# A change to a kernel

A Trainium2 kernel in raw Bass. Each change is traced through the code before it is run; then its result is given, and at the end why.

## The inputs

From the reference program:

~~~python
D_MODEL = 1024
BATCH = 1
SEQ = 128
DEPTH = 2
DEC_BATCH = 1
DEC_SEQ = 512
PAST_LEN = 256
GRID_W = 64
Q_BLOCK = 128
ROPE_THETA = 10000.0
EPS = 1e-6
N_MOD = 6
HEAD_DIM = 64
MIX_W = D_MODEL
MLA_HEADS = 6
MLA_NOPE = 32
MLA_ROPE = 32
MLA_V = 64
KV_RANK = 128
GQA_HEADS = 6
GQA_KV_HEADS = 2
GQA_GROUP = GQA_HEADS // GQA_KV_HEADS
DIFF_HEADS = 4
DIFF_QK = 32
DIFF_V = 64
MLA_W = MLA_HEADS * MLA_V
GQA_W = GQA_HEADS * HEAD_DIM
DIFF_W = DIFF_HEADS * DIFF_V
IN_SIZES = (MLA_HEADS * (MLA_NOPE + MLA_ROPE), KV_RANK, MLA_ROPE,
            GQA_HEADS * HEAD_DIM, GQA_KV_HEADS * HEAD_DIM, GQA_KV_HEADS * HEAD_DIM,
            DIFF_HEADS * 2 * DIFF_QK, DIFF_HEADS * 2 * DIFF_QK, DIFF_HEADS * DIFF_V)
IN_COLS = sum(IN_SIZES)
N_GROUPS = 4
EXPERTS_PER_GROUP = 4
N_EXPERTS = N_GROUPS * EXPERTS_PER_GROUP
TOP_K = 2
D_FF_EXPERT = 256
kernel_name = 'hybrid_diffusion_prefix_trunk_step'
~~~

The reference program's inputs, by name, type and shape:

~~~text
x_prompt: float32 [1, 128, 1024]
x_sample: float32 [1, 512, 1024]
c: float32 [1, 1024]
cache_mla_ckv: float32 [1, 2, 256, 128]
cache_mla_krope: float32 [1, 2, 256, 32]
cache_gqa_k: float32 [1, 2, 256, 2, 64]
cache_gqa_v: float32 [1, 2, 256, 2, 64]
cache_diff_k: float32 [1, 2, 256, 4, 2, 32]
cache_diff_v: float32 [1, 2, 256, 4, 64]
c_ctx: float32 [1024]
norm1_g: float32 [2, 1024]
norm2_g: float32 [2, 1024]
w_mod: float32 [2, 1024, 6144]
b_mod: float32 [2, 6144]
w_in: float32 [2, 1024, 1952]
mla_kv_norm_g: float32 [2, 128]
mla_w_uk: float32 [2, 128, 6, 32]
mla_w_uv: float32 [2, 128, 6, 64]
gqa_q_norm_g: float32 [2, 64]
gqa_k_norm_g: float32 [2, 64]
diff_lambda: float32 [2, 4, 32]
diff_norm_g: float32 [2, 64]
w_out: float32 [2, 1024, 1024]
moe_w_group: float32 [2, 1024, 4]
moe_b_group: float32 [2, 4]
moe_w_router: float32 [2, 1024, 16]
moe_b_router: float32 [2, 16]
moe_w_gate: float32 [2, 16, 1024, 256]
moe_w_up: float32 [2, 16, 1024, 256]
moe_w_down: float32 [2, 16, 256, 1024]
final_norm_g: float32 [1024]
~~~

## The kernel

This version passes the check below. Parts that the changes do not touch are left out, as marked.

~~~python
from contextlib import ExitStack, nullcontext
import numpy as np
import concourse.bass as bass
from concourse import mybir
F32 = mybir.dt.float32
I32 = mybir.dt.int32
ALU = mybir.AluOpType
ACT = mybir.ActivationFunctionType
AX = mybir.AxisListType
P = 128
D = 1024
KC = D // P
DEPTH = 2
T_CTX, T_LAT, PAST = 128, 512, 256
NT = (T_CTX + T_LAT) // P
EPS = 1e-6
GRID_W = 64
# ... lines 18 to 21 left out
NE, NGRP, EPG = 16, 4, 4
BLK = [(0, 512), (512, 928), (928, 1440), (1440, 1952)]
N_PAIR = 2 * NT * P
HALF = P // 2
N_ET = ((N_PAIR + NE * HALF) // HALF - 1 + 1) // 2
N_HALF = 2 * N_ET
# ... lines 28 to 34 stand in the diff
KCOL = [0, 128, 768, 256, 384, 512, 640]
SEEN = [0, 1, 3, 4, 5, 6]
KEYS = NU * P
N_PR = 10
N_U = 8
# ... lines 40 to 54 left out
RING = 4
N_MOD = 12
MOD_FIRST = 4
LATE = (3, 2, 0, 1)
EVEN_SLOTS = (LATE[0], LATE[2])
def step_tables():
    at = [LATE[x % RING] for x in range(NE)] + [0]
    a, form = [], []
    for x in range(NE):
        odd, even = (x, x + 1) if x % 2 else (x + 1, x)
        a += [at[x], at[odd]]
        form += [2, EVEN_SLOTS.index(LATE[even % RING])]
    out = np.zeros((2, 2, NE), np.float32)
    for k, g in enumerate((a, form)):
# ... lines 69 to 72 left out
def ring_uses():
    uses = [("mod", 0, j, j) for j in range(MOD_FIRST)]
    for l in range(DEPTH):
# ... lines 76 to 78 left out
        if l + 1 < DEPTH:
            uses += [("mod", l + 1, j, LATE[j]) for j in range(MOD_FIRST)]
        uses += [("moe", l, e, LATE[e]) for e in range(RING)]
    return uses
USES = ring_uses()
USE_AT = {u[:3]: g for g, u in enumerate(USES)}
SLOT_AT = {u[:3]: u[3] for u in USES}
USE_BEFORE = [max((h for h in range(g) if USES[h][3] == u[3]), default=None) for g, u in enumerate(USES)]
USE_CUM = [16 * sum({"moe": 0, "out": 4}.get(v[0], 1) for v in USES[:g + 1] if v[3] == u[3])
           for g, u in enumerate(USES)]
def trunk(nc, a, o):
# ... lines 90 to 95 left out
    with ctx:
        def sb(name, cols, dt=F32):
            return ctx.enter_context(nc.sbuf_tensor(name, [P, cols], dt))
        def sem(name):
            return ctx.enter_context(nc.semaphore(name))
        x = sb("x", NT * D)
        hT_region = sb("hT_region", KC * NT * P)
        ring = sb("ring", RING * 4096)
        arena = sb("arena", 6 * KEYS + NU * 768 + NT * D)
# ... lines 105 to 130 left out
        small = sb("small", 160)
# ... lines 132 to 143 left out
        idx = sb("idx", N_ET, I32)
        experts_i = sb("experts_i", EI_USED + 1, I32)
# ... lines 146 to 148 left out
        slot = [ring[:, s * 4096:(s + 1) * 4096] for s in range(RING)]
        kT = arena[:, 0:6 * KEYS].rearrange("p (j n) -> p j n", j=6)
        V0 = 6 * KEYS
        V = arena[:, V0:V0 + NU * 768].rearrange("p (u n) -> p u n", u=NU)
        Q0 = V0 + NU * 768
        q_tok = [arena[:, Q0 + t * D:Q0 + (t + 1) * D] for t in range(NT)]
        gate1c, gate1l = arena[:, 1024:2048], arena[:, 0:1024]
        b2b = arena[:, 2048:4096].rearrange("p (k n) -> p k n", k=2)
        gate2c = qT[:, 0:D]
        gain_f = arena[:, 0:1024]
        gain_b = q_tok[4]
        a2b = arena[:, Q0 + 2 * D:Q0 + 4 * D].rearrange("p (k n) -> p k n", k=2)
        DN0 = 4096
        y_out = [arena[:, 13312 + 1024 * s:13312 + 1024 * (s + 1)] for s in range(2)]
# ... lines 163 to 165 left out
        y_in = [[v[:, 1024 * k:1024 * (k + 1)] for k in range(2)]
                for v in (hT_region[:, 0:2048], hT_region[:, 2048:4096], arena[:, V0 + 4 * 768:V0 + 4 * 768 + 2048],
                          arena[:, Q0 + D:Q0 + 3 * D], arena[:, Q0 + 3 * D:Q0 + 5 * D])]
# ... lines 169 to 171 left out
        pr = [[ring[:, 3 * 4096 + 768 * (2 * s + k):3 * 4096 + 768 * (2 * s + k + 1)] for k in range(2)]
              for s in range(2)] + [[ring[:, 4 * 4096 - 1024:4 * 4096 - 256], q_tok[0][:, 0:768]]]
# ... lines 174 to 186 left out
        ss1, rs1 = small[:, 0:5], small[:, 5:10]
        ss9, rs9 = small[:, 10:19], small[:, 20:29]
        inv9 = small[:, 30:39]
        lam4 = small[:, 86:90]
        lam = small[:, 90:91]
        neglam = small[:, 91:92]
# ... lines 193 to 199 stand in the diff
        two = lane[:, 0:N_HALF:2]
        k_view = [k_tok[:, 640 * s:640 * (s + 1)] for s in range(2)]
        gate2l = modrow[:, 0:D]
        def mod_rows_of(j):
            if j < MOD_FIRST:
# ... lines 205 to 209 left out
            return [v[:, 128 * h:128 * (h + 1)] for v in mod_rows_of(j) for h in range(2)]
        def mod_colsT(l):
            return ps[:, 6, 384:416] if l == 0 else ps[:, 7, 0:32]
        def mod_bank(j):
            return 2 + j % 2 if j < MOD_FIRST else 1 + 2 * (j % 2)
# ... lines 215 to 224 stand in the diff
        s_cond = sem("s_cond")
        s_modbias = sem("s_modbias")
        s_rowout = [sem(f"s_rowout{s}") for s in range(2)]
        s_x0 = sem("s_x0")
        s_rope = sem("s_rope")
# ... lines 230 to 236 left out
        s_hg = [[sem(f"s_hg{l}_{s}") for s in range(2)] for l in range(DEPTH)]
        s_yout = [[sem(f"s_yout{l}_{s}") for s in range(2)] for l in range(DEPTH)]
# ... lines 239 to 301 left out
        experts_ready = sem("experts_ready")
# ... lines 303 to 305 left out
        gu_done = [sem(f"gu_done{l}") for l in range(DEPTH)]
# ... lines 307 to 310 left out
        dn_done = [sem(f"dn_done{l}") for l in range(DEPTH)]
# ... lines 312 to 324 left out
        def row_b(v, n, parts=P):
            return v.unsqueeze(0).to_broadcast([parts, n])
# ... lines 327 to 341 left out
        def y_copy_a(act, l, i):
            with if_used(act, i):
                act.wait_ge(dn_done[l], i + 1)
# ... lines 345 to 350 left out
        def load_tiles_used(eng, l):
            eng.wait_ge(experts_ready, l + 1)
            tiles_used[eng] = eng.value_load(experts_i[0:1, EI_USED:EI_USED + 1], min_val=MIN_ET, max_val=N_ET)
        def if_used(eng, i):
            return eng.If(tiles_used[eng] > i) if i >= MIN_ET else nullcontext()
        def else_inc(eng, i, signal, by, count):
            if i >= MIN_ET:
                with eng.Else():
                    eng.wait_ge(signal, count)
                    eng.sem_inc(signal, by)
        RT = [0]
        def rt(n, base=work):
            v = base[:, RT[0]:RT[0] + n]
            RT[0] += n
            return v
# ... lines 366 to 368 left out
            return v.rearrange("p (t g e) -> p t g e", t=NT, g=NGRP)
        r_gm, r_gs, r_gex, r_gtop = rt(5), rt(20), rt(20), rt(5)
        r_t1, r_t2, r_t3, r_og = rt(20), rt(20), rt(5), rt(20)
        r_sel, r_es, r_m1, r_m2, r_o1, r_o2 = rt(80), rt(20), rt(5), rt(5), rt(20), rt(20)
        r_es2, r_d, r_ex2, r_den = rt(20), rt(5), rt(5), rt(5)
# ... lines 374 to 381 stand in the diff
        tile_hot = hT_region[:, 2048:2048 + 2 * NT * N_ET].rearrange("p (k i) -> p k i", i=N_ET)
        pair_tok = hT_region[:, 2560:2560 + 2 * NT * N_ET].rearrange("p (k i) -> p k i", i=N_ET)
        place_hot = hT_region[:, 3072:3072 + 2 * NT * P].rearrange("p (k n) -> p k n", n=P)
        @block.sync
        def _(sp):
            for k, src in enumerate((a["c_ctx"], a["c"][0])):
                sp.dma_start(cond[:, k * KC:(k + 1) * KC], src.rearrange("(p c) -> p c", c=KC)).then_inc(s_cond, 16)
            def slot_free(g):
                uk, ul, ui, _ = USES[USE_BEFORE[g]]
                if uk == "mod":
                    sp.wait_ge(mod_done, ul * N_MOD + ui + 1)
                elif uk == "in":
                    sp.wait_ge(z_done, ul * 4 * NT + 4 * (NT - 1) + ui + 1)
                    if ui == 3:
                        sp.wait_ge(pv_done, (ul + 1) * NUT)
                elif uk == "out":
                    sp.wait_ge(wo_done, ul * 15 + 3 * (NT - 1) + ui + 1)
                else:
                    sp.wait_ge(gu_done[ul], N_ET)
            def gate_up_weights(l, e, to, landed):
                dst = to.rearrange("p (c k n) -> p c k n", c=KC, k=2)
                for k, name in enumerate(("moe_w_gate", "moe_w_up")):
                    sp.dma_start(dst[:, :, k, :], a[name].rearrange("l e (p c) f -> (l e) p c f", c=KC)[e]
                                 ).then_inc(landed, 16)
# ... lines 406 to 448 stand in the diff
                if kind == "in" and i < 2 and l >= 1:
                    sp.wait_ge(s_yin[i], l * 32)
                if USE_BEFORE[g] is not None:
                    slot_free(g)
                if kind == "out":
                    c0, c1 = WO_COLS[i]
                    wo, dst = a["w_out"][l], to[:, 0:KC * (c1 - c0)].rearrange("p (c n) -> p c n", c=KC)
                    for rows, p0, c_ in ((wo[0:384], 0, 0), (wo[384:576], 0, 3), (wo[576:768], 64, 3),
# ... lines 457 to 459 left out
                        sp.dma_start(dst[p0:p0 + np_, c_:c_ + nc_, :],
                                     rows.rearrange("(c p) n -> p c n", p=np_)[:, :, c0:c1]
                                     ).then_inc(w_landed[at], 16)
                    continue
                name, (c0, c1) = {"mod": ("w_mod", (i * 512, (i + 1) * 512)), "in": ("w_in", BLK[min(i, 3)])}[kind]
                sp.dma_start(to[:, 0:KC * (c1 - c0)].rearrange("p (c n) -> p c n", c=KC),
                             a[name][l].rearrange("(p c) n -> p c n", c=KC)[:, :, c0:c1]
                             ).then_inc(w_landed[at], 16)
        @block.gpsimd
        def _(pool):
# ... lines 470 to 475 left out
            pool.memset(negh, -0.5)
            pool.memset(inv9[:, 0:1], 1.0 / RANK)
            pool.memset(inv9[:, 1:9], 1.0 / 64)
            pool.iota(desc[:], pattern=[[-1, 4]], base=4, channel_multiplier=0,
# ... lines 480 to 494 stand in the diff
                               pattern=[[1, P]], channel_multiplier=-1)
            pool.affine_select(out=lt[:], in_=lt[:], compare_op=ALU.is_gt, fill=0.0, base=0,
                               pattern=[[1, NT], [-1, NT]], channel_multiplier=0)
            pool.drain()
# ... lines 499 to 502 left out
            pool.sem_inc(c_const, 1)
# ... lines 504 to 515 left out
            def small_in(l):
                k2 = k_tok[:].rearrange("p (b n) -> p b n", b=2)
                return [
# ... lines 519 to 531 left out
                    (df_col[0:64, :], a["diff_norm_g"][l].unsqueeze(1)),
                    (df_col[64:128, :], a["diff_norm_g"][l].unsqueeze(1)),
# ... lines 534 to 561 left out
            dma(by_step[0:1, :, :].rearrange("p k n -> p (k n)"),
                a["step_tables"].rearrange("k m e -> (k m e)").unsqueeze(0)).then_inc(s_fill, 16)
# ... lines 564 to 568 left out
            for l in range(DEPTH):
# ... lines 570 to 577 left out
                if l == 0:
                    dma(y_rows[MIN_ET * P:, :].rearrange("(i p) n -> p i n", p=P),
                        x_t[0].unsqueeze(1).to_broadcast([P, N_ET - MIN_ET, D])).then_inc(s_fill, 16)
# ... lines 581 to 636 left out
                for i in range(N_ET):
                    with if_used(pool, i):
# ... lines 639 to 645 left out
                        ).then_inc(s_hg[l][i % 2], 16)
# ... lines 647 to 684 left out
        def _(act):
# ... lines 686 to 694 left out
            def norm1_sums(l, t):
# ... lines 696 to 703 left out
                act.activation(xn[t % 2], x_t[t], ACT.Square, scale=D ** -0.5,
                               accum_out=ss1[:, t:t + 1]).then_inc(ss1_ready, 1)
# ... lines 706 to 725 left out
            def final_sums(t):
                act.wait_ge(x_ready, (DEPTH - 1) * NT + t + 1)
                act.activation(work[:, 1024 * (t % 2):1024 * (t % 2 + 1)], x_t[t], ACT.Square, scale=D ** -0.5,
                               accum_out=ssf[:, t:t + 1]).then_inc(f_ss, 1)
                act.drain()
            for l in range(DEPTH):
# ... lines 732 to 778 left out
                def probs(k, m):
# ... lines 780 to 784 left out
                    act.activation(v, v, ACT.Exp, bias=negm[:, 2 * (k % 3) + m:2 * (k % 3) + m + 1], scale=-1.0,
                                   accum_out=sums[:, c:c + 1]).then_inc(exp_done, 1)
                def probsT(k, b):
                    t, p = divmod(k, N_PR)
                    u = UNIT_OF[p]
                    to = prT[u % 2]
# ... lines 791 to 797 left out
                    else:
                        act.activation(to[:, 512 * b:512 * (b + 1)], ps[:, 4 + b, :], ACT.Copy).then_inc(pt_evac[b], 1)
# ... lines 800 to 823 left out
                def norm2_sums(t):
# ... lines 825 to 828 left out
                    act.activation(h2, x_t[t], ACT.Square, scale=D ** -0.5,
                                   accum_out=ss2[:, t:t + 1]).then_inc(ss2_ready, 1)
# ... lines 831 to 846 left out
                def rows_in(i):
                    with if_used(act, i):
                        act.wait_ge(gt_done[l], i + 1)
                        if i >= 2:
                            act.wait_ge(gu_done[l], i - 1)
                        act.activation(hgT[i % 2][:, 4:8, :], ps[:, 1, :].rearrange("p (c n) -> p c n", c=4),
                                       ACT.Copy).then_inc(gt_evac_a[l], 1)
                def gate_exp(i):
                    with if_used(act, i):
                        act.wait_ge(gu_done[l], i + 1)
# ... lines 857 to 887 left out
        def _(dve):
            tt, ts, stt, cp = dve.tensor_tensor, dve.tensor_scalar, dve.scalar_tensor_tensor, dve.tensor_copy
            red = dve.tensor_reduce
# ... lines 891 to 897 left out
            def final_scale(t):
                dve.wait_ge(s_final, 16)
                dve.wait_ge(f_rs, t + 1)
                stt(x_t[t], x_t[t], rsf[:, t:t + 1], gain_f, ALU.mult, ALU.mult).then_inc(f_out, 1)
# ... lines 902 to 913 left out
            for l in range(DEPTH):
# ... lines 915 to 924 left out
                def norm_x(t):
                    dve.wait_ge(rs1_ready, l * NT + t + 1)
                    ts(xn[t % 2], x_t[t], rs1[:, t:t + 1], None, ALU.mult).then_inc(xn_ready, 1)
# ... lines 928 to 949 left out
                def z_block(t, b):
# ... lines 951 to 1001 left out
                    else:
# ... lines 1003 to 1012 left out
                        dve.sem_inc(k_ready, 1)
# ... lines 1014 to 1036 left out
                red(lam4[:, 0:2], lw, AX.X, ALU.add).then_inc(lam_s, 1)
# ... lines 1038 to 1043 left out
                def query_copy(t):
                    dve.wait_ge(qt_done, l * 2 * NT + 2 * t + 1)
                    cp(qT[:, (t % 2) * D:(t % 2) * D + 512], ps[:, 4, :]).then_inc(qt_evac_d, 1)
                def row_max(k, m):
# ... lines 1048 to 1055 left out
                    ts(o_, i_, -pair_of(p)[4], None, ALU.mult, ALU.min, accum_out=col).then_inc(m_ready, 1)
                def probsT(k):
# ... lines 1058 to 1061 left out
                    cp(prT[u % 2][:, 512:1024], ps[:, 5, :]).then_inc(pt_evac[1], 1)
                def difference(k):
# ... lines 1064 to 1072 left out
                    to = p1
                    if p in (6, 8):
                        to = dbuf if t else dctx
# ... lines 1076 to 1082 left out
                    stt(to, p2, coef[:, 1:2], p1, ALU.mult, ALU.add).then_inc(d_ready, 1)
# ... lines 1084 to 1132 left out
                def mixer_in(t):
                    k = min(t, 1)
                    if t == 0:
                        dve.wait_ge(s_bcast, (l + 1) * (16 * 5))
                        for q in range(2):
                            stt(a2b[:, q, :], a2b[:, q, :], 1.0, gain_b, ALU.add, ALU.mult)
                        dve.drain()
                    dve.wait_ge(rs2_ready, l * NT + t + 1)
                    stt(h2, x_t[t], rs2[:, t:t + 1], a2b[:, k, :], ALU.mult, ALU.mult)
                    dve.drain()
                    tt(h2, h2, b2b[:, k, :], ALU.add).then_inc(h2_ready, 1)
                def h2T_copy(t):
# ... lines 1145 to 1147 left out
                    cp(h2T[:, 0:4, :], ps[:, 6, :].rearrange("p (c n) -> p c n", c=4)).then_inc(h2T_evac_d, 1)
# ... lines 1149 to 1169 left out
                def bc(v, n):
                    return v.unsqueeze(2).to_broadcast([P, NT, n])
                def first_of(vals, top, out):
                    tt(v3(r_t1, 4), vals, bc(top, 4), ALU.is_equal)
                    dve.drain()
                    tt(v3(r_t2, 4), v3(r_t1, 4), desc[:].unsqueeze(1).to_broadcast([P, NT, 4]), ALU.mult)
                    dve.drain()
                    red(r_t3, v3(r_t2, 4), AX.X, ALU.max)
# ... lines 1178 to 1180 left out
                red(r_gm, G, AX.X, ALU.max)
                dve.drain()
                tt(v3(r_gs, 4), G, bc(r_gm, 4), ALU.subtract).then_inc(r_sub, 1)
                first_of(G, r_gm, r_og)
                tt(v4(r_sel), E.rearrange("p t (g e) -> p t g e", g=NGRP),
                   v3(r_og, 4).unsqueeze(3).to_broadcast([P, NT, NGRP, EPG]), ALU.mult)
                dve.drain()
                red(v3(r_es, 4), r_sel.rearrange("p (t g e) -> p t e g", t=NT, g=NGRP), AX.X, ALU.add)
                dve.drain()
                red(r_m1, v3(r_es, 4), AX.X, ALU.max)
                dve.drain()
                first_of(v3(r_es, 4), r_m1, r_o1)
                stt(r_es2, r_o1, -3.0e38, r_es, ALU.mult, ALU.add)
                dve.drain()
                red(r_m2, v3(r_es2, 4), AX.X, ALU.max)
                dve.drain()
                tt(r_d, r_m2, r_m1, ALU.subtract).then_inc(r_sub, 1)
                first_of(v3(r_es2, 4), r_m2, r_o2)
                for O_, o_ in ((r_O1, r_o1), (r_O2, r_o2)):
                    tt(v4(O_), v3(r_og, 4).unsqueeze(3).to_broadcast([P, NT, NGRP, EPG]),
                       v3(o_, 4).unsqueeze(2).to_broadcast([P, NT, NGRP, EPG]), ALU.mult)
                dve.drain()
                tt(r_M, r_O1, r_O2, ALU.add).then_inc(r_mask, 1)
                tt(r_le.rearrange("p (e s) -> p e s", e=NE), lane[:, 0:NE].unsqueeze(2).to_broadcast([P, NE, NE]),
                   lane[:, 0:NE].unsqueeze(1).to_broadcast([P, NE, NE]), ALU.is_ge)
                dve.wait_ge(r_count, l + 1)
                cp(r_cn, ps[:, 6, 128:208])
                cp(r_rank, ps[:, 6, 256:336])
                dve.drain()
                big4 = r_big[:, 0:NT * NE * NT].rearrange("p (t e s) -> p t e s", t=NT, e=NE)
                tt(big4, r_cn.rearrange("p (s e) -> p e s", e=NE).unsqueeze(1).to_broadcast([P, NT, NE, NT]),
                   v3(lt[:], NT).unsqueeze(2).to_broadcast([P, NT, NE, NT]), ALU.mult)
                red(r_c, r_cn.rearrange("p (s e) -> p e s", e=NE), AX.X, ALU.add)
                dve.drain()
                red(v3(r_add, NE), big4, AX.X, ALU.add)
# ... lines 1216 to 1218 left out
                tt(b3, r_c.unsqueeze(2).to_broadcast([P, NE, C_MAX]),
                   k64.unsqueeze(1).to_broadcast([P, NE, C_MAX]), ALU.is_gt)
                dve.drain()
                red(r_nt, b3, AX.X, ALU.add)
                dve.drain()
                b5 = r_big[:, 0:NE * NE].rearrange("p (e s) -> p e s", e=NE)
                tt(b5, r_nt.unsqueeze(1).to_broadcast([P, NE, NE]),
                   r_le.rearrange("p (e s) -> p e s", e=NE), ALU.mult)
                dve.drain()
                red(r_incl, b5, AX.X, ALU.add)
                dve.drain()
                tt(r_excl, r_incl, r_nt, ALU.subtract)
                ts(r_par, r_incl[:, 0:NE:2], 0.5, None, ALU.mult)
                dve.drain()
                halves = lane[:, 0:N_ET + 1]
                b7 = r_big[:, 0:NE // 2 * (N_ET + 1)].rearrange("p (e s) -> p e s", s=N_ET + 1)
                tt(b7, r_par.unsqueeze(2).to_broadcast([P, NE // 2, N_ET + 1]),
                   halves.unsqueeze(1).to_broadcast([P, NE // 2, N_ET + 1]), ALU.is_equal)
                ts(r_lim[:, 0:NE:2], r_nt[:, 0:NE:2], float(HALF), -float(HALF), ALU.mult, ALU.add)
                ts(r_lim[:, 1:NE:2], r_nt[:, 1:NE:2], 0.0, float(HALF), ALU.mult, ALU.add)
                dve.drain()
                red(r_par, b7, AX.X, ALU.add)
                tt(v3(r_add, NE), v3(r_rank, NE), r_lim.unsqueeze(1).to_broadcast([P, NT, NE]), ALU.is_ge)
                dve.drain()
                ts(r_par, r_par, -float(HALF), float(HALF), ALU.mult, ALU.add)
                dve.drain()
                par2 = r_par.unsqueeze(1).unsqueeze(3).to_broadcast([P, NT, NE // 2, 2])
                a4 = r_add.rearrange("p (t e k) -> p t e k", t=NT, k=2)
                tt(a4, a4, par2, ALU.mult)
                ts(r_excl, r_excl, float(HALF), None, ALU.mult)
                dve.drain()
                tt(r_excl[:, 1:NE:2], r_excl[:, 1:NE:2], r_par, ALU.subtract)
                tt(r_rank, r_rank, r_add, ALU.add)
                dve.drain()
                tt(v3(r_rank, NE), v3(r_rank, NE), r_excl.unsqueeze(1).to_broadcast([P, NT, NE]), ALU.add)
# ... lines 1254 to 1257 left out
                red(r_sl[:, 0:NT], v3(r_O1, NE), AX.X, ALU.add)
                red(r_sl[:, NT:2 * NT], v3(r_O2, NE), AX.X, ALU.add)
                dve.drain()
                def by_tile(v):
                    return v.unsqueeze(2).to_broadcast([P, 2 * NT, N_ET])
                tiles = iota_t[:, 0:N_ET].unsqueeze(1).to_broadcast([P, 2 * NT, N_ET])
                cp(slots_i[:], r_sl).then_inc(slots_ready, 1)
                ts(r_tl, r_sl, 1.0 / P, None, ALU.mult)
                dve.drain()
                tt(tile_hot, by_tile(r_tl), tiles, ALU.is_ge)
                dve.drain()
                red(r_tl, tile_hot, AX.X, ALU.add)
                dve.drain()
                ts(r_tl, r_tl, -1.0, None, ALU.add)
                dve.drain()
                stt(r_sl, r_tl, -float(P), r_sl, ALU.mult, ALU.add)
                tt(tile_hot, by_tile(r_tl), tiles, ALU.is_equal)
                dve.drain()
                tt(place_hot, r_sl.unsqueeze(2).to_broadcast([P, 2 * NT, P]),
                   lane[:].unsqueeze(1).to_broadcast([P, 2 * NT, P]), ALU.is_equal)
                tok = tok_id[:].unsqueeze(2).to_broadcast([P, NT, N_ET])
                for k in range(2):
                    last = tt(pair_tok[:, k * NT:(k + 1) * NT, :], tile_hot[:, k * NT:(k + 1) * NT, :], tok, ALU.mult)
                last.then_inc(r_hot, 1)
                b6 = r_big[0:1, :].rearrange("p (i e) -> p i e", e=NE)
# ... lines 1283 to 1313 stand in the diff
                red(r_gtop, v3(r_gex, 4), AX.X, ALU.add)
                ts(r_den, r_ex2, 1.0, None, ALU.add)
                dve.drain()
                tt(r_den, r_den, r_gtop, ALU.mult)
                dve.drain()
# ... lines 1319 to 1321 left out
                def rows_in(i):
                    with if_used(dve, i):
                        dve.wait_ge(gt_done[l], i + 1)
                        if i >= 2:
                            dve.wait_ge(gu_done[l], i - 1)
                        cp(hgT[i % 2][:, 0:4, :], ps[:, 0, :].rearrange("p (c n) -> p c n", c=4)).then_inc(gt_evac_d[l], 1)
                def hidden(i):
                    with if_used(dve, i):
                        G_ = ps[:, 2 + i % 2, :]
                        dve.wait_ge(sig_done[l], i + 1)
                        ts(sig[i % 2], sig[i % 2], 1.0, None, ALU.add)
# ... lines 1333 to 1340 left out
                def hiddenT(i):
                    with if_used(dve, i):
                        dve.wait_ge(ht_done[l], i + 1)
                        if i >= 2:
                            dve.wait_ge(dn_done[l], i - 1)
                        cp(hidT[i % 2], ps[:, 4, 0:FF].rearrange("p (c n) -> p c n", c=2)).then_inc(ht_evac[l], 1)
                def y_copy(i):
                    with if_used(dve, i):
                        dve.wait_ge(dn_done[l], i + 1)
                        y_buffer_free(dve, l, i)
                        cp(y_out[i % 2][:, 0:512], ps[:, 5, :]).then_inc(y_evac_d[l], 1)
                load_tiles_used(dve, l)
                rows_in(0)
                for i in range(N_ET + 1):
                    if i >= 1:
                        hiddenT(i - 1)
                    if i + 1 < N_ET:
                        rows_in(i + 1)
                    if i < N_ET:
# ... lines 1360 to 1369 left out
        def _(pe):
# ... lines 1371 to 1373 left out
            pe.sem_inc(k2_done, 1)
            pe.sem_inc(hT_evac, 1)
            pe.sem_inc(kA_evac, 1)
            pe.sem_inc(kB_evac, 1)
            pe.wait_ge(c_cond, 1)
            pe.wait_ge(c_const, 1)
            def mod_chunk(l, j):
# ... lines 1381 to 1384 left out
                w = slot[USES[g][3]].rearrange("p (c n) -> p c n", c=KC)
# ... lines 1386 to 1390 left out
            def mod_T(l):
# ... lines 1392 to 1394 left out
                for j in range(2):
                    if j == 1:
                        pe.wait_ge(modT_done, 2 * l + 1)
                    for c in range(KC):
                        at = 2 * (KC * j + c)
                        last = pe.transpose(mod_colsT(l)[:, at:at + 2], modrow[32 * j:32 * j + 2, c:D:KC],
# ... lines 1401 to 1429 left out
            for l in range(DEPTH):
                w_slots = {}
                def landed(kind, i):
                    g = USE_AT[kind, l, i]
                    pe.wait_ge(w_landed[USES[g][3]], USE_CUM[g])
                    return slot[USES[g][3]]
# ... lines 1436 to 1443 left out
                def z_block(t, b):
                    if t == 0:
                        w_slots["in", b] = landed("in", b)
# ... lines 1447 to 1489 left out
                def scores(k):
                    t, p = divmod(k, N_PR)
                    block_, plane, rows, n, _ = pair_of(p)
# ... lines 1493 to 1567 left out
                def factors_T(t):
                    pe.wait_ge(fac_ready, l * NT + t + 1)
                    for r in range(2):
                        for q in range(4):
                            u = 4 * r + q
                            for m in range(2):
                                last = mm(ps[64 * m:64 * (m + 1), 4 + r, q * P:(q + 1) * P],
                                          fac[:, 2 * u + m:2 * u + m + 1].to_broadcast([P, 64]), ident[:],
# ... lines 1576 to 1605 left out
                def out_block(t, b):
                    n = 3 * t + b
                    if t == 0:
                        w_slots["out", b] = landed("out", b)
# ... lines 1610 to 1666 left out
                for k in range(2 * NT):
                    last = mm(ps[:, 6, 352:352 + N_ET], place_hot[:, k, :], pair_tok[:, k, :],
                              start=(k == 0), stop=(k == 2 * NT - 1))
                last.then_inc(r_rows, 1)
                def rows_T(i):
                    with if_used(pe, i):
                        pe.wait_ge(s_hg[l][i % 2], 16 * (i // 2 + 1))
                        if i >= 1:
                            pe.wait_ge(gt_evac_d[l], i)
                            pe.wait_ge(gt_evac_a[l], i)
                        else:
                            pe.wait_ge(xo_done, l * 15 + 15)
                        for c in range(KC):
# ... lines 1680 to 1700 stand in the diff
                            wb = slot[b].rearrange("p (c n) -> p c n", c=KC)
                            for c in range(KC):
                                mm(g[0:HALF, :], h[:, c, 0:HALF], wa[:, c, :], start=(c == 0), stop=(c == KC - 1))
                                last = mm(g[HALF:P, :], h[:, c, HALF:P], wb[:, c, :],
                                          start=(c == 0), stop=(c == KC - 1))
                            last.then_inc(gu_done[l], 1)
                        with pe.If(form[i] > 1):
                            for c in range(KC):
                                last = mm(g, h[:, c, :], wa[:, c, :], start=(c == 0), stop=(c == KC - 1))
                            last.then_inc(gu_done[l], 1)
                        with pe.Else():
                            with pe.If(form[i] > 0):
                                of_two(EVEN_SLOTS[1])
                            with pe.Else():
                                of_two(EVEN_SLOTS[0])
                    else_inc(pe, i, gu_done[l], 1, i)
                def hidden_T(i):
                    with if_used(pe, i):
                        pe.wait_ge(hid_ready[l], i + 1)
                        if i >= 1:
                            pe.wait_ge(ht_evac[l], i)
                        for c in range(2):
                            last = tr(ps[:, 4, c * P:(c + 1) * P], hid[i % 2][:, c:FF:2])
# ... lines 1724 to 1739 stand in the diff
                            for k in range(2):
                                y = ps[:, 5 + k, :]
                                for c in range(2):
                                    cols = slice(k * 512, (k + 1) * 512)
                                    mm(y[0:HALF, :], h[:, c, 0:HALF], wa[:, c, cols], start=(c == 0), stop=(c == 1))
                                    last = mm(y[HALF:P, :], h[:, c, HALF:P], wb[:, c, cols],
                                              start=(c == 0), stop=(c == 1))
                            last.then_inc(dn_done[l], 1)
                        with pe.If(form[i] > 1):
                            for k in range(2):
                                for c in range(2):
                                    last = mm(ps[:, 5 + k, :], h[:, c, :], wa[:, c, k * 512:(k + 1) * 512],
                                              start=(c == 0), stop=(c == 1))
                            last.then_inc(dn_done[l], 1)
                        with pe.Else():
                            with pe.If(form[i] > 0):
                                of_two(EVEN_SLOTS[1])
                            with pe.Else():
# ... lines 1758 to 1764 stand in the diff
                        gate_up(i)
                    if i >= 1:
                        hidden_T(i - 1)
                    if i + 1 < N_ET:
                        rows_T(i + 1)
# ... lines 1770 to 1780 left out
def _rope_table():
# ... lines 1782 to 1785 left out
    row, col = (n // GRID_W).astype(np.float32), (n % GRID_W).astype(np.float32)
    for rot, c0 in ((32, 0), (64, 32)):
        quarter = rot // 4
        inv = (np.float32(ROPE_THETA) ** (-np.arange(quarter, dtype=np.float32) / np.float32(quarter))).astype(np.float32)
        ang = np.concatenate([row[:, None] * inv, col[:, None] * inv], axis=-1)
# ... lines 1791 to 1793 left out
def _layer_consts():
    out = np.zeros((DEPTH, 8), np.float32)
    for i in range(DEPTH):
        lam_init = 0.8 - 0.6 * float(np.exp(-0.3 * i))
        out[i, 0], out[i, 1] = lam_init, 1.0 - lam_init
    return out
def kernel(**inputs):
# ... lines 1801 to 1815 left out
    return tuple(r.results[0][f"out_{name}"] for name, _ in _OUTS)
~~~

## The check

Each version is built for the chip and then run in the instruction-level simulator with its race detector on. The run must end, and the outputs must be finite and agree with the reference within bounds. A version can fail by a data race, a semaphore race, a deadlock, NaN or inf, wrong values, a read of memory that it has not written, or a refusal by the build. The simulator fills memory that was never written with NaN and refuses most reads of bytes that still belong to an earlier tile.

## Change 1, to the kernel above

~~~diff
--- before.py
+++ after.py
@@ -28,7 +28,8 @@
 C_MAX = NT * P // HALF
 N_SLOT = N_ET * P
 MIN_ET = -(-N_PAIR // P)
-EI_SLOT, EI_NEW, EI_A, EI_FORM, EI_USED = N_HALF, 2 * N_HALF, 3 * N_HALF, 3 * N_HALF + N_ET, 4 * N_HALF
+EI_RING, EI_ARENA, EI_FORM, EI_LAST, EI_DONE = (N_ET * k for k in range(5))
+EI_USED = EI_DONE + NE
 N_SMALL_IN = 20
 N_SMALL_FIRST = 12
 NU = 2 + NT
@@ -193,7 +194,6 @@
         ss2, rs2 = small[:, 104:109], small[:, 109:114]
         ssf, rsf = small[:, 114:119], small[:, 119:124]
         fac, negh = small[:, 39:55], small[:, 55:71]
-        slot_step = small[:, 124:140]
         by_step = lane_w[:, 0:64].rearrange("p (k n) -> p k n", k=2)
         k64 = small[:, 140:150]
         iota_t = lane[:, 0:N_HALF]
@@ -215,10 +215,10 @@
         mod_c = modcol[:].rearrange("p (j k c) -> p j k c", j=2, k=2)
         silu_v = silu_c[:].rearrange("p (k c) -> p k c", k=2)
         w_landed = [sem(f"w_landed{s}") for s in range(RING)]
-        wgu_first = [sem(f"wgu_first{e}") for e in range(RING)]
-        wd_first = [sem(f"wd_first{e}") for e in range(RING)]
-        wgu_landed = [[sem(f"wgu_landed{l}_{s}") for s in range(RING)] for l in range(DEPTH)]
-        wd_landed = [[sem(f"wd_landed{l}_{s}") for s in range(RING)] for l in range(DEPTH)]
+        wgu_landed = [sem(f"wgu_landed{e}") for e in range(RING)]
+        wd_landed = [sem(f"wd_landed{e}") for e in range(RING)]
+        gu_loaded = [sem(f"gu_loaded{l}") for l in range(DEPTH)]
+        dn_loaded = [sem(f"dn_loaded{l}") for l in range(DEPTH)]
         s_setup_dma = sem("s_setup_dma")
         s_small = sem("s_small")
         s_vcache = sem("s_vcache")
@@ -374,8 +374,8 @@
         r_O1, r_O2, r_M = rt(80), rt(80), rt(80)
         r_cn, r_rank, r_big, r_add = rt(80), rt(80), rt(N_HALF * NE), rt(80)
         r_c, r_nt, r_incl, r_excl = rt(16), rt(16), rt(16), rt(16)
-        r_sl, r_tl, r_ex = rt(2 * NT), rt(2 * NT), rt(N_HALF)
-        r_at, r_one, r_two, r_used = rt(N_HALF), rt(N_HALF), rt(N_ET), rt(1)
+        r_sl, r_tl, r_ex = rt(2 * NT), rt(2 * NT), rt(1)
+        r_ends, r_last = rt(NE), rt(N_ET)
         r_par, r_lim, r_steps, r_le = rt(NE // 2), rt(NE), rt(2 * N_ET), rt(NE * NE)
         assert RT[0] <= 2048
         r_wide = hT_region[:, 4352:4352 + N_HALF * NE]
@@ -406,43 +406,43 @@
             def down_weights(l, e, to, landed):
                 sp.dma_start(to.rearrange("p (c n) -> p c n", c=2),
                              a["moe_w_down"].rearrange("l e (p c) n -> (l e) p c n", c=2)[e]).then_inc(landed, 16)
-            def first_of_expert(u):
-                return sp.If(sp.value_load(experts_i[0:1, EI_NEW + u:EI_NEW + u + 1], min_val=0, max_val=1) > 0)
-            def expert_and_slot(l, u):
-                e = sp.value_load(experts_i[0:1, u:u + 1], min_val=0, max_val=NE - 1)
-                at = sp.value_load(experts_i[0:1, EI_SLOT + u:EI_SLOT + u + 1], min_val=0, max_val=RING - 1)
-                return sp.snap(l * NE + e), at
-            def gate_up_of_step(l, i):
-                sp.wait_ge(gu_done[l], i - 1)
-                for u in (2 * i, 2 * i + 1):
-                    with first_of_expert(u):
-                        e, at = expert_and_slot(l, u)
-                        gate_up_weights(l, e, ring[:, bass.ds(sp.snap(at * 4096), 4096)], wgu_landed[l][u % RING])
-                    with sp.Else():
-                        sp.sem_inc(wgu_landed[l][u % RING], 32)
-            def down_of_step(l, i):
-                sp.wait_ge(dn_done[l], i - 1)
-                for u in (2 * i, 2 * i + 1):
-                    with first_of_expert(u):
-                        e, at = expert_and_slot(l, u)
-                        down_weights(l, e, arena[:, bass.ds(sp.snap(at * 2048 + DN0), 2048)], wd_landed[l][u % RING])
-                    with sp.Else():
-                        sp.sem_inc(wd_landed[l][u % RING], 16)
+            def steps_of(l, e):
+                return sp.value_load(experts_i[0:1, EI_DONE + e:EI_DONE + e + 1], min_val=1, max_val=N_ET)
+            def gate_up_of(l, e):
+                if e >= RING:
+                    sp.wait_ge(gu_done[l], steps_of(l, e - RING))
+                gate_up_weights(l, l * NE + e, slot[LATE[e % RING]], wgu_landed[e % RING])
+            def down_of(l, e):
+                if e >= RING:
+                    sp.wait_ge(dn_done[l], steps_of(l, e - RING))
+                at = DN0 + 2048 * LATE[e % RING]
+                down_weights(l, l * NE + e, arena[:, at:at + 2048], wd_landed[e % RING])
+            def pass_on(l, e):
+                sp.wait_ge(wgu_landed[e % RING], 32 * (NE // RING * l + e // RING + 1))
+                sp.sem_inc(gu_loaded[l], 1)
+                sp.wait_ge(wd_landed[e % RING], 16 * (NE // RING * l + e // RING + 1))
+                sp.sem_inc(dn_loaded[l], 1)
             for g, (kind, l, i, at) in enumerate(USES):
                 to = slot[at]
                 if kind == "moe":
+                    if i == 2:
+                        sp.wait_ge(s_hg[l][0], 16)
                     slot_free(g)
-                    gate_up_weights(l, l * NE + i, to, wgu_first[i])
+                    gate_up_of(l, i)
                     if i == 0:
                         sp.wait_ge(wo_done, l * 15 + 15)
-                    down_weights(l, l * NE + i, arena[:, DN0 + 2048 * at:DN0 + 2048 * (at + 1)], wd_first[i])
+                    down_of(l, i)
                     if i == RING - 1:
                         sp.wait_ge(experts_ready, l + 1)
-                        for step in range(2, N_ET + 1):
-                            if step < N_ET:
-                                gate_up_of_step(l, step)
-                            if step > 2:
-                                down_of_step(l, step - 1)
+                        pass_on(l, 0)
+                        pass_on(l, 1)
+                        for e in range(RING, NE + 3):
+                            if e < NE:
+                                gate_up_of(l, e)
+                            if RING < e <= NE:
+                                down_of(l, e - 1)
+                            if e - 2 < NE:
+                                pass_on(l, e - 2)
                     continue
                 if kind == "in" and i == 0 and l == 0:
                     sp.wait_ge(w_landed[2], 16)
@@ -480,15 +480,12 @@
                       allow_small_or_imprecise_dtypes=True)
             pool.iota(k64, pattern=[[HALF, C_MAX]], base=0, channel_multiplier=0,
                       allow_small_or_imprecise_dtypes=True)
-            for e in range(RING):
-                pool.memset(slot_step[:, e:NE:RING], float(LATE[(e + 1) % RING] - LATE[e]))
             pool.iota(tok_id[:], pattern=[[P, NT]], base=0, channel_multiplier=1,
                       allow_small_or_imprecise_dtypes=True)
             pool.iota(lane[:], pattern=[[1, P]], base=0, channel_multiplier=0,
                       allow_small_or_imprecise_dtypes=True)
             pool.drain()
             pool.memset(k64[:, 0:1], -1.0)
-            pool.memset(slot_step[:, NE - 1:NE], 0.0)
             pool.affine_select(out=ident[:], in_=ident[:], compare_op=ALU.not_equal, fill=1.0, base=0,
                                pattern=[[-1, P]], channel_multiplier=1)
             pool.affine_select(out=tri[:], in_=tri[:], compare_op=ALU.is_gt, fill=0.0, base=0,
@@ -1283,31 +1280,28 @@
                 row = slice(0, 1)
                 tt(b6, r_incl[row, :].unsqueeze(1).to_broadcast([1, N_HALF, NE]),
                    iota_t[row, :].unsqueeze(2).to_broadcast([1, N_HALF, NE]), ALU.is_le)
-                ts(r_two[row, :], two[row, :], r_incl[row, NE - 1:NE], None, ALU.is_lt, ALU.add,
-                   accum_out=r_used[row, :])
-                dve.drain()
-                red(r_ex[row, :], b6, AX.X, ALU.add)
-                ts(experts_i[row, EI_USED:EI_USED + 1], r_used[row, :], 0.0, None, ALU.add)
+                b8 = r_wide[row, 0:NE * N_ET].rearrange("p (e i) -> p e i", e=NE)
+                tt(b8, r_incl[row, :].unsqueeze(2).to_broadcast([1, NE, N_ET]),
+                   two[row, :].unsqueeze(1).to_broadcast([1, NE, N_ET]), ALU.is_gt)
+                dve.drain()
+                red(r_ends[row, :], b8, AX.X, ALU.add)
+                red(r_last[row, :], b6[:, 1:N_HALF:2, :], AX.X, ALU.add)
+                dve.drain()
+                cp(experts_i[row, EI_DONE:EI_DONE + NE], r_ends[row, :])
+                cp(experts_i[row, EI_USED:EI_USED + 1], r_ends[row, NE - 1:NE])
+                ts(experts_i[row, EI_LAST:EI_LAST + N_ET], r_last[row, :], 1.0, float(NE), ALU.add, ALU.min)
                 b8 = r_big[row, :].rearrange("p (i n) -> p i n", n=2 * NE)
                 b9 = r_wide[row, :].rearrange("p (i n) -> p i n", n=2 * NE)
                 for k in range(2):
-                    dve.drain()
                     tt(b9, b8, by_step[row, k, :].unsqueeze(1).to_broadcast([1, N_ET, 2 * NE]), ALU.mult)
                     dve.drain()
                     red(r_steps[row, k * N_ET:(k + 1) * N_ET], b9, AX.X, ALU.add)
-                dve.drain()
-                tt(b6, b6, slot_step[row, :].unsqueeze(1).to_broadcast([1, N_HALF, NE]), ALU.mult)
-                ts(r_ex[row, :], r_ex[row, :], float(NE - 1), None, ALU.min)
-                dve.drain()
-                red(r_at[row, :], b6, AX.X, ALU.add)
-                tt(r_one[row, 1:N_HALF], r_ex[row, 1:N_HALF], r_ex[row, 0:N_HALF - 1], ALU.subtract)
-                dve.drain()
-                ts(experts_i[row, EI_SLOT:EI_SLOT + N_HALF], r_at[row, :], float(LATE[0]), None, ALU.add)
-                cp(experts_i[row, 0:N_HALF], r_ex[row, :])
-                ts(experts_i[row, EI_A:EI_A + N_ET], r_steps[row, 0:N_ET], float(LATE[0]), None, ALU.add)
-                ts(experts_i[row, EI_FORM:EI_FORM + N_ET], r_steps[row, N_ET:2 * N_ET], 2.0, None, ALU.add)
-                stt(experts_i[row, EI_NEW + 1:EI_NEW + N_HALF], r_ex[row, 1:N_HALF], float(RING), r_one[row, 1:N_HALF],
-                    ALU.is_ge, ALU.mult).then_inc(experts_ready, 1)
+                    dve.drain()
+                a_ = r_steps[row, 0:N_ET]
+                ts(experts_i[row, EI_RING:EI_RING + N_ET], a_, 4096.0, 4096.0 * LATE[0], ALU.mult, ALU.add)
+                ts(experts_i[row, EI_ARENA:EI_ARENA + N_ET], a_, 2048.0, DN0 + 2048.0 * LATE[0], ALU.mult, ALU.add)
+                ts(experts_i[row, EI_FORM:EI_FORM + N_ET], r_steps[row, N_ET:2 * N_ET], 2.0, None, ALU.add
+                   ).then_inc(experts_ready, 1)
                 dve.wait_ge(r_rows, l + 1)
                 cp(idx[:], ps[:, 6, 352:352 + N_ET]).then_inc(idx_ready, 1)
                 dve.wait_ge(r_exp, 2 * l + 2)
@@ -1680,21 +1674,19 @@
                             last = tr(ps[:, c // 4, (c % 4) * P:(c % 4 + 1) * P], hg[i % 2][:, c:D:KC])
                         last.then_inc(gt_done[l], 1)
                 def gate_up(i):
-                    form[i] = pe.value_load(experts_i[0:1, EI_FORM + i:EI_FORM + i + 1], min_val=0, max_val=2)
-                    a_at[i] = pe.value_load(experts_i[0:1, EI_A + i:EI_A + i + 1], min_val=0, max_val=RING - 1)
+                    form[i], last_e[i], at_ring, at_arena[i] = (
+                        pe.value_load(experts_i[0:1, k + i:k + i + 1], min_val=lo, max_val=hi)
+                        for k, lo, hi in ((EI_FORM, 0, 2), (EI_LAST, 1, NE), (EI_RING, 0, (RING - 1) * 4096),
+                                          (EI_ARENA, DN0, DN0 + (RING - 1) * 2048)))
                     with if_used(pe, i):
-                        for u in (2 * i, 2 * i + 1):
-                            if u < RING:
-                                pe.wait_ge(wgu_first[u], 32 * (l + 1))
-                            else:
-                                pe.wait_ge(wgu_landed[l][u % RING], 32 * (u // RING))
+                        pe.wait_ge(gu_loaded[l], last_e[i])
                         pe.wait_ge(gt_evac_d[l], i + 1)
                         pe.wait_ge(gt_evac_a[l], i + 1)
                         if i >= 2:
                             pe.wait_ge(hid_ready[l], i - 1)
                         elif l + 1 < DEPTH:
                             pe.wait_ge(mod_evac, (l + 1) * N_MOD + MOD_FIRST)
-                        wa = ring[:, bass.ds(pe.snap(a_at[i] * 4096), 4096)].rearrange("p (c n) -> p c n", c=KC)
+                        wa = ring[:, bass.ds(at_ring, 4096)].rearrange("p (c n) -> p c n", c=KC)
                         g = ps[:, 2 + i % 2, :]
                         h = hgT[i % 2]
                         def of_two(b):
@@ -1724,16 +1716,12 @@
                         last.then_inc(ht_done[l], 1)
                 def down(i):
                     with if_used(pe, i):
-                        for u in (2 * i, 2 * i + 1):
-                            if u < RING:
-                                pe.wait_ge(wd_first[u], 16 * (l + 1))
-                            else:
-                                pe.wait_ge(wd_landed[l][u % RING], 16 * (u // RING))
+                        pe.wait_ge(dn_loaded[l], last_e[i])
                         pe.wait_ge(ht_evac[l], i + 1)
                         if i >= 1:
                             pe.wait_ge(y_evac_d[l], i)
                             pe.wait_ge(y_evac_a[l], i)
-                        wa = arena[:, bass.ds(pe.snap(a_at[i] * 2048 + DN0), 2048)].rearrange("p (c n) -> p c n", c=2)
+                        wa = arena[:, bass.ds(at_arena[i], 2048)].rearrange("p (c n) -> p c n", c=2)
                         h = hidT[i % 2]
                         def of_two(b):
                             wb = arena[:, DN0 + 2048 * b:DN0 + 2048 * (b + 1)].rearrange("p (c n) -> p c n", c=2)
@@ -1758,7 +1746,7 @@
                                 of_two(EVEN_SLOTS[0])
                     else_inc(pe, i, dn_done[l], 1, i)
                 load_tiles_used(pe, l)
-                form, a_at = {}, {}
+                form, last_e, at_arena = {}, {}, {}
                 rows_T(0)
                 for i in range(N_ET + 1):
                     if i < N_ET:
~~~

### Trace

1. The hunks, in order.
- Constants: N_PAIR = 1280, HALF = 64, N_ET = 18, N_HALF = 36, MIN_ET = 10. EI_RING, EI_ARENA, EI_FORM, EI_LAST, EI_DONE become 0, 18, 36, 54, 72, and EI_USED = 88.
- `slot_step` (a view of `small`) goes.
- Semaphores: 24 weight semaphores go. `wgu_landed[4]`, `wd_landed[4]`, `gu_loaded[2]`, `dn_loaded[2]` come.
- Scratch: `r_ex` shrinks, `r_at`, `r_one`, `r_two`, `r_used` go, and `r_ends`, `r_last` come.
- SP: weights are loaded per expert into static slots, with `pass_on` and a new `s_hg` wait.
- Pool: two memsets go.
- DVE: new tables in `experts_i`.
- PE `gate_up` and `down`: register-valued waits and direct offsets.

2. Table sizes. `experts_i` has EI_USED + 1 = 89 columns. The ranges 0:18, 18:36, 36:54, 54:72, 72:88 and column 88 do not overlap. Scratch removed is 35 + 36 + 36 + 18 + 1 and scratch added is 34, so the 2048 limit holds. Semaphores fall by 12.

3. DVE values. `pool.memset(k64[:, 0:1], -1.0)` gives every expert at least one half-tile. `r_ends[e]` counts the i with 2i < incl[e], that is ceil(incl[e]/2), in 1..18. `r_last[i]` counts the experts with incl <= 2i+1, which is the index of the expert of half 2i+1. Adding one and capping at 16 gives how many experts must be loaded, in 1..16. Both agree with the `value_load` bounds. With incl = 1, 2, 3, 4: ends = 1, 1, 2, 2; last is 2 for step 0 and 4 for step 1.

4. DVE hazards. Does b9 overwrite `r_wide` while `r_ends` is being reduced from it? A drain stands after the two `red` lines, before the first `tt(b9, ...)`. b6 needs 576 elements of `r_big`, and the new b8 needs 288 of the 576 in `r_wide`. `r_wide` begins at 4352, where `place_hot` (3072 + 1280) ends. A drain stands between the second `r_steps` reduction and the readers of `a_`. The offsets 4096·a + 12288 and 2048·a + DN0 + 6144 are exact in fp32. This place closes.

5. Landing counts. Can two experts on one `wgu_landed` mix? `gate_up_of(l, e)` issues two DMAs worth 32 in all. The previous user e-4 was passed on before trip e, and `pass_on` waits for the full 32·(4l + e//4 + 1). The down side has 16 per use in the same way: `down_of(e)` runs at trip e+1. The Trainium skill's DMA page says only the full count means that all data landed, and each wait is for a full count. `gu_loaded` and `dn_loaded` have one incrementer and rise in expert order. This closes.

6. Slot reuse. `sp.wait_ge(gu_done[l], steps_of(l, e - RING))` waits for every step that reads expert e-4, and `dn_done` does the same for the arena. Expert e is written into LATE[e % 4], so no reader is overtaken.

7. New wait `sp.wait_ge(s_hg[l][0], 16)` at i = 2. Step 0 is always used (MIN_ET = 10), so its gather increments this semaphore. Its printed input is the router's result, and by the printed `wo_done` wait at i = 0 SP has passed the out-projection. The gather's own waits are left out. No printed line makes it depend on experts 2 or 3.

8. SP progress, gate side. Trip e runs `gate_up_of(e)`, then `down_of(e-1)`, then `pass_on(e-2)`. Before trip 4, `pass_on(0)` and `pass_on(1)` have run. On entry to trip e, experts 0..e-3 are passed, so `gu_loaded` = e-2. `gate_up_of(e)` needs `gu_done` >= ends[e-4]. The last such step holds at most experts e-4 and e-3, so PE needs `gu_loaded` >= e-2. That is met. Trip 4 needs 2, and 2 is there.

9. SP progress, down side. `down_of(e-1)` waits for `dn_done` >= ends[x] with x = e-5. Which gate-up steps must PE run first? In iteration i PE issues `gate_up(i)`, then `hidden_T(i-1)`. `down(i-1)` waits `pe.wait_ge(ht_evac[l], i)`, and that evacuation on DVE waits for `ht_done` from `hidden_T(i-1)`. So `down(ends[x]-1)` cannot happen until `gate_up(ends[x])`, the following step, has passed `pe.wait_ge(gu_loaded[l], last_e[i])`. At that moment `gu_loaded` is e-2 = x+3, because `pass_on(e-2)` stands after `down_of(e-1)` in SP's program.

10. What does step ends[x] need? If incl[x] is even, its halves are the first two after expert x, at most x+1 and x+2, so it needs x+3. That is met. If incl[x] is odd, the step's last half is half incl[x]+2. When experts x+1 and x+2 each have one half, that half belongs to x+3, so it needs x+4. SP has only x+3.

11. By hand with x = 0, e = 5 and half counts 1, 1, 1, then at least 1. Step 0 holds experts 0, 1; step 1 holds 2, 3. Trip 4: `gu_done` reaches 1, expert 4's gate is issued, and `pass_on(2)` makes `gu_loaded` 3. Trip 5: `gate_up_of(5)` waits for ends[1] = 1, met. `down_of(4)` waits for `dn_done` >= 1. PE is at `gate_up(1)`, which waits for `gu_loaded` >= 4 and so for `pass_on(3)`, the next call on SP. `hidden_T(0)` and `down(0)` are behind PE's wait. Each waits for the other for ever.

12. How general is it? The pattern is an odd incl[x] with experts x+1 and x+2 holding at most 64 pairs each, for x in 0..11, in either layer. The mean is 1280/16 = 80 pairs, so an expert at or below 64 needs only a modest imbalance. Group routing after a shift shared by all sample tokens makes imbalance plausible, and 24 places offer the pattern. With nearly even counts (two halves each) it never occurs. The counts are not printed, so the hang depends on the data.

13. Tail. `down_of(15)` falls in trip 16, `pass_on(15)` in trip 17, and trip 18 does nothing. Unused steps have `last_e` capped at 16 and sit inside `if_used`. PE still loads four registers' worth per step, as two loads and two snaps did.

14. Weighing. Memory, counts and tables close. The one fault is the cycle SP `down_of(e-1)` → PE `gate_up(ends[x])` → SP `pass_on(e-2)`, met whenever two consecutive small experts follow an odd running total. With sixteen experts averaging 80 pairs against a 64 boundary, in two layers, meeting it at least once is somewhat more likely than not. The forecast is a hang. If the counts avoid the pattern, the version passes.

Verdict before the run: it deadlocks (chance of passing: 40 in 100).

### Result

The version deadlocked.

~~~text
DeadlockException: Deadlock detected!
simulate(): machine quiescent with 5 timeline(s) still parked — deadlock:
  Core 0: SP waits for PE, PE waits for SP.
  The program has branches, so an instruction said to be still to come may never run.
  Core 0: SP is stuck at I-280 (DMACopy, kernel.py:407): dn_done0 (Sem228) is 7 and must be >= 8. PE I-12749 (Matmult, kernel.py:1739) would add 1, but comes 93 instructions after I-12515, where PE is stuck; 40 more instructions would add to it.
  Core 0: PE is stuck at I-12515 (EventSemaphore, just after kernel.py:1678): gu_loaded0 (Sem112) is 7 and must be >= 8. SP I-282 (EventSemaphore, just before kernel.py:410) would add 1, but comes 1 instruction after I-280, where SP is stuck; 8 more instructions would add to it.
  Core 0: PL is stuck at I-1206 (EventSemaphore, just before kernel.py:632): y_evac_d0 (Sem230) is 7 and must be >= 8. DVE I-5113 (TensorCopy, kernel.py:1345) would add 1, but comes 12 instructions after I-5097, where DVE is stuck; 10 more instructions would add to it.
  Core 0: ACT is stuck at I-2649 (EventSemaphore, just before kernel.py:856): gu_done0 (Sem218) is 8 and must be >= 9. PE I-12572 (Matmult, kernel.py:1701) would add 1, but comes 18 instructions after I-12515, where PE is stuck; 37 more instructions would add to it.
  Core 0: DVE is stuck at I-5097 (EventSemaphore, just before kernel.py:1340): ht_done0 (Sem224) is 7 and must be >= 8. PE I-12706 (Matmult, kernel.py:1367) would add 1, but comes 73 instructions after I-12515, where PE is stuck; 10 more instructions would add to it.
~~~

## Trying a fix

Steps 9 and 10 found it: with x = 4 and e = 9, `down_of(8)` awaits `dn_done0` 8, `gate_up(8)` awaits `gu_loaded0` 8, and `pass_on(7)` stands behind. A repair can pass expert e - 2 before the down wait; its loads are already issued.

~~~diff
--- before.py
+++ after.py
@@ -440,8 +440,8 @@
                             if e < NE:
                                 gate_up_of(l, e)
+                            if e - 2 < NE:
+                                pass_on(l, e - 2)
                             if RING < e <= NE:
                                 down_of(l, e - 1)
-                            if e - 2 < NE:
-                                pass_on(l, e - 2)
                     continue
                 if kind == "in" and i == 0 and l == 0:
~~~

At `down_of(e - 1)` the count `gu_loaded` is now e - 1 = x + 4, the most that step ends[x] can need. The gate-side count is still e - 2, and `pass_on(e - 2)` waits only for loads issued by trip e - 1. Each landing semaphore still sees its full count before reuse. The remaining risk is a race or wrong table value that the hang hid, in later steps or layer 1; that seems the smaller part. Chance of passing: 84 in 100.

The patched version passed the check.

The run confirms that the reordered `pass_on` cures the fault on the check's data; the patched version was not run on a chip. Other expert counts rest on the arithmetic alone. The repair need not have moved all of `pass_on`: only its `gu_loaded` increment, with the wait for the gate and up weights, had to stand before the down wait. So the patch adds one order that the cycle did not call for: the down load of expert e - 2 must land before that of e - 1 is issued, so the overlap of those two loads is given up. The new tables and per-expert loads stay.

## Why change 1 failed

Rule, from the code and message: an engine must not hold an increment behind a wait that needs it. Before the change PE waited on the weights' own semaphores, and `gate_up_of_step(l, step)` stood before `down_of_step(l, step - 1)`, so the loads or increments that PE needed first were already issued. A chip would hang too: the Trainium skill's hang page names unsatisfiable semaphore waits as a cause.

The trace in hindsight. Steps 9 and 10 decided it, and they hold. Step 11's hand case (x = 0) is the same pattern; the run met it at x = 4 in layer 0. Step 12 left the expert counts open, since they are not printed; the result settles that the test data holds the pattern. Step 7 rested partly on the gather's left-out waits; SP got past that wait in layer 0 of the failing run, and the patched version, which leaves the wait in place, ran to its end.

To carry over. When one engine forwards landed weights to another and also issues loads that wait on that consumer, check for each wait which later step the consumer must first pass, and whether the increment for that step stands before the wait; try small and odd tile counts.
